# A change to a kernel

A Trainium2 kernel in Tile. Each change is traced through the code before it is run; then its result is given, and at the end why.

## The inputs

From the reference program:

~~~python
D_MODEL = 1024
BATCH = 1
SEQ = 1024
DEPTH = 2
N_MIXERS = 2
N_ATTN_LAYERS = (DEPTH + 1) // 2
N_SGU_LAYERS = DEPTH // 2
N_HEADS = 16
N_KV_HEADS = 4
HEAD_DIM = 64
Q_PER_KV = N_HEADS // N_KV_HEADS
WINDOW = 128
BLOCK = 128
Q_DIM = N_HEADS * HEAD_DIM
KV_DIM = N_KV_HEADS * HEAD_DIM
QKV_DIM = Q_DIM + 2 * KV_DIM
ALIBI_MAX_BIAS = 8.0
CHUNK = 128
SGU_HALF = 3 * D_MODEL
N_SGU_GROUPS = 8
SGU_GROUP_DIM = SGU_HALF // N_SGU_GROUPS
D_FF = 2816
CONV_WIDTH = 3
EPS = 1e-6
kernel_name = "hybrid_swa_sgu_convffn_trunk"
_drawn_inputs = setup_inputs
def setup_inputs(seed: int = 0) -> dict:
    key = jax.random.key(seed)
    ks = jax.random.split(key, 24)
    f32 = jnp.float32
    def nrm(k, shape, scale):
        return jax.random.normal(k, shape, f32) * scale
    nA, nB = N_ATTN_LAYERS, N_SGU_LAYERS
    return {
        "x": nrm(ks[0], (BATCH, SEQ, D_MODEL), 1.0),
        "attn_w_qkv": nrm(ks[1], (nA, D_MODEL, QKV_DIM), D_MODEL ** -0.5),
        "attn_b_qkv": nrm(ks[2], (nA, QKV_DIM), 0.02),
        "attn_sinks": nrm(ks[3], (nA, N_HEADS), 1.0),
        "attn_w_o": nrm(ks[4], (nA, Q_DIM, D_MODEL), Q_DIM ** -0.5),
        "attn_b_o": nrm(ks[5], (nA, D_MODEL), 0.02),
        "sgu_w_in": nrm(ks[6], (nB, D_MODEL, 2 * SGU_HALF), D_MODEL ** -0.5),
        "sgu_ln_g": 1.0 + nrm(ks[7], (nB, SGU_HALF), 0.05),
        "sgu_ln_b": nrm(ks[8], (nB, SGU_HALF), 0.02),
        "sgu_w_s": nrm(ks[9], (nB, N_SGU_GROUPS, CHUNK, CHUNK), CHUNK ** -0.5),
        "sgu_b_s": 1.0 + nrm(ks[10], (nB, N_SGU_GROUPS, CHUNK), 0.05),
        "sgu_w_out": nrm(ks[11], (nB, SGU_HALF, D_MODEL), SGU_HALF ** -0.5),
        "ffn_w_in": nrm(ks[12], (DEPTH, D_MODEL, 2 * D_FF), D_MODEL ** -0.5),
        "ffn_conv_w": nrm(ks[13], (DEPTH, CONV_WIDTH, D_FF), CONV_WIDTH ** -0.5),
        "ffn_conv_b": nrm(ks[14], (DEPTH, D_FF), 0.02),
        "ffn_w_out": nrm(ks[15], (DEPTH, D_FF, D_MODEL), D_FF ** -0.5),
        "norm_mix_pre": 1.0 + nrm(ks[16], (DEPTH, D_MODEL), 0.05),
        "norm_mix_post": 1.0 + nrm(ks[17], (DEPTH, D_MODEL), 0.05),
        "norm_ffn_pre": 1.0 + nrm(ks[18], (DEPTH, D_MODEL), 0.05),
        "norm_ffn_post": 1.0 + nrm(ks[19], (DEPTH, D_MODEL), 0.05),
    }
def setup_inputs(seed=0):
    import zlib
    import numpy as np
    out = dict(_drawn_inputs(seed))
    spreads = {}
    factors = {'sgu_ln_g': 3.713, 'sgu_ln_b': 21.816, 'ffn_conv_b': 3.548, 'sgu_b_s': 4.823}
    for name, (base, spread) in spreads.items():
        noise = np.random.default_rng([zlib.crc32(name.encode()), seed]).standard_normal(out[name].shape)
        drawn = base * np.exp(spread * noise) if base else spread * noise
        out[name] = __import__('jax').numpy.asarray(drawn.astype(out[name].dtype))
    for name, factor in factors.items():
        out[name] = (out[name] * factor).astype(out[name].dtype)
    return out
~~~

## The kernel

This version passes the check below. Parts that the changes do not touch are left out, as marked.

~~~python
from collections import deque
from contextlib import ExitStack
import concourse.bass as bass
import concourse.tile as tile
from concourse import mybir
from concourse.masks import make_identity
from concourse._compat import with_exitstack
F32 = mybir.dt.float32
F32R = mybir.dt.float32r
AF = mybir.ActivationFunctionType
ALU = mybir.AluOpType
P = 128
D = 1024
S = 1024
KC = D // P
NT = S // P
HALF = 512
NHEAD = 16
QD = 1024
KVD = 256
HD = 64
SGH = 3072
NG = 8
DFF = 2816
EPS = 1e-6
NEG = -1.0e30
GRP = 2
PLAIN_FFN = 1
PLAIN_V = 2
V = lambda nc: nc.vector
G = lambda nc: nc.gpsimd
EN = dict(t1=V, t2=V, t3=G, t4=G)
LOP = 3
@with_exitstack
def trunk_kernel(
    ctx: ExitStack,
    tc: tile.TileContext,
    x, w_qkv, b_qkv, sinks, w_o, b_o,
    sw_in, ln_g, ln_b, w_s, b_s, sw_out,
    fw_in, conv_w, conv_b, fw_out,
    n_mix_pre, n_mix_post, n_ffn_pre, n_ffn_post,
    out,
):
# ... lines 44 to 46 left out
    const = ctx.enter_context(tc.tile_pool(name="const", bufs=1))
    hp = ctx.enter_context(tc.tile_pool(name="hp", bufs=1))
    accp = ctx.enter_context(tc.tile_pool(name="accp", bufs=NT))
    rawp = ctx.enter_context(tc.tile_pool(name="rawp", bufs=2))
    wp = ctx.enter_context(tc.tile_pool(name="wp", bufs=8))
    tap = ctx.enter_context(tc.tile_pool(name="tap", bufs=8))
    work = ctx.enter_context(tc.tile_pool(name="work", bufs=3))
    xnp = ctx.enter_context(tc.tile_pool(name="xnp", bufs=4))
    gainp = ctx.enter_context(tc.tile_pool(name="gainp", bufs=1))
    tiny = ctx.enter_context(tc.tile_pool(name="tiny", bufs=4))
    dram = ctx.enter_context(tc.tile_pool(name="dram", bufs=1, space=bass.MemoryType.DRAM))
    psum = ctx.enter_context(tc.tile_pool(name="psum", bufs=4, space=bass.MemoryType.PSUM))
    pso = ctx.enter_context(tc.tile_pool(name="pso", bufs=2, space=bass.MemoryType.PSUM))
    pst = ctx.enter_context(tc.tile_pool(name="pst", bufs=2, space=bass.MemoryType.PSUM))
    def mm_bank():
        return psum.tile([P, HALF], F32, name="mm", tag="mm")
    def out_bank():
        return pso.tile([P, HALF], F32, name="ob", tag="ob")
    def tr_bank():
        return pst.tile([P, HALF], F32, name="tb", tag="tb")
    ident = const.tile([P, P], F32, name="ident")
    make_identity(nc, ident)
    mhalf = const.tile([P, NT], F32, name="mhalf")
    nc.gpsimd.memset(mhalf, -0.5)
    def columns(name, rows):
        stage = work.tile([P, D], F32, name="stage", tag="work")
        n = 0
        for r in rows:
            dst = stage[n:n + r.shape[0], :P]
            if len(r.shape) == 3:
                dst = dst.rearrange("r (i d) -> r i d", i=r.shape[1])
            nc.sync.dma_start(out=dst, in_=r)
            n += r.shape[0]
        t = mm_bank()
        nc.tensor.transpose(out=t[:, :n], in_=stage[:n, :P], identity=ident[:n, :n])
        sb = const.tile([P, n], F32, name=name)
        nc.scalar.copy(out=sb, in_=t[:, :n])
        return sb
    cws, lncols = [], []
    def bcast(name, row, n, pool):
        t = pool.tile([P, n], F32, name=name, tag=name)
        nc.sync.dma_start(out=t, in_=row.partition_broadcast(P))
        return t
    lo_turn = [0]
    def unit(src_aps, shape):
        raw = rawp.tile(shape, F32, name="raw", tag="raw")
        for sl, src in src_aps:
            nc.sync.dma_start(out=raw[sl], in_=src)
        hi = wp.tile(shape, F32R, name="whi", tag="w")
        lo = wp.tile(shape, F32R, name="wlo", tag="w")
        nc.scalar.copy(out=hi, in_=raw)
        lo_turn[0] += 1
        eng = nc.gpsimd if lo_turn[0] % LOP == 0 else nc.vector
        eng.tensor_tensor(out=lo, in0=raw, in1=hi.bitcast(F32), op=ALU.subtract)
        return hi, lo
    ALLS = (slice(None),)
    def in_unit(w, col):
        return unit([(ALLS, w[:, col:col + P].rearrange("(c p) n -> p c n", p=P))], [P, KC, P])
    def out_unit(src_aps):
        return unit(src_aps, [P, D])
    def passes(hi, lo, mhi, mlo):
        return ((hi, mhi), (hi, mlo), (lo, mhi))
    def in_proj(wu, h, half, parts=1):
        ps = mm_bank()
        m = HALF // parts
        for i in range(parts):
            cs = slice(i * m, (i + 1) * m)
            n = 0
            for k in range(KC):
                for a, b in passes(*wu, *h[half]):
                    nc.tensor.matmul(ps[:, cs], a[:, k, :], b[:, k, cs], start=n == 0, stop=n == 3 * KC - 1)
                    n += 1
        return ps
    def half_of(i):
        return slice(i * HALF, (i + 1) * HALF)
    def tok(t):
        return slice(t * P, (t + 1) * P)
    def split_act(pool, src, half_cols):
        hi = pool.tile([P, half_cols], F32R, name="ahi", tag="act")
        lo = pool.tile([P, half_cols], F32R, name="alo", tag="act")
        nc.scalar.copy(out=hi, in_=src)
        nc.vector.tensor_tensor(out=lo, in0=src, in1=hi.bitcast(F32), op=ALU.subtract)
        return hi, lo
    def rstd_of(ss, scale, n=1):
        r = tiny.tile([P, n], F32, name="rstd", tag="rstd")
        nc.gpsimd.tensor_scalar(out=r, in0=ss, scalar1=scale, scalar2=EPS, op0=ALU.mult, op1=ALU.add)
        nc.gpsimd.tensor_tensor(out=r, in0=r, in1=mhalf[:, :n], op=ALU.pow)
        return r
    def rms(src, junk):
        ss = tiny.tile([P, 1], F32, name="ss", tag="ss")
        if len(junk.shape) == 3:
            src = src.rearrange("p (k q) -> p k q", q=P)
        nc.scalar.activation(junk, src, AF.Square, accum_out=ss)
        return rstd_of(ss, 1.0 / D)
    def new_half(i):
        return (hp.tile([P, KC, HALF], F32R, name=f"hhi{i}", tag=f"hhi{i}"),
                hp.tile([P, KC, HALF], F32R, name=f"hlo{i}", tag=f"hlo{i}"))
    deferred = deque()
    def poke(keep=0):
        if len(deferred) > keep:
            deferred.popleft()()
    def flush(keep=0):
        while len(deferred) > keep:
            poke(keep)
    def new_xn():
        flush(3)
        return xnp.tile([P, D], F32, name="xn", tag="xn")
    def h_slots(h, t):
        if len(h) == t // 4:
            h.append(new_half(t // 4))
        return [a[:, :, tok(t % 4)] for a in h[t // 4]]
    def pre_norm(xt, xn, g, h, t):
        hhi, hlo = h_slots(h, t)
        r = rms(xt, hlo)
        nc.vector.scalar_tensor_tensor(out=xn, in0=xt, scalar=r, in1=g, op0=ALU.mult, op1=ALU.mult)
        def transposes():
            for q in range(2):
                tp = tr_bank().rearrange("p (k q) -> p k q", q=P)
                ks = slice(4 * q, 4 * q + 4)
                for k in range(4):
                    nc.tensor.transpose(out=tp[:, k, :], in_=xn[:, tok(4 * q + k)], identity=ident)
                nc.scalar.copy(out=hhi[:, ks], in_=tp)
                nc.vector.tensor_tensor(out=hlo[:, ks], in0=tp, in1=hhi.bitcast(F32)[:, ks], op=ALU.subtract)
        deferred.append(transposes)
    class Sub:
        def __init__(self, x_src, x_dst, g_post, g_pre, bias=None):
            self.x_src, self.x_dst = x_src, x_dst
            self.acc = [None] * NT
            self.bias = bias
            self.gpost = bcast("gpost", g_post, D, gainp)
            self.gpre = None if g_pre is None else bcast("gpre", g_pre, D, gainp)
            self.h = []
            self.banks = 0
        def bank(self):
            self.banks += 1
            return out_bank() if self.bias is not None or self.banks % 3 == 0 else mm_bank()
        def xtile(self, t):
            if self.gpre is not None:
                xt = work.tile([P, D], F32, name="xt", tag="work")
            else:
                if t % 4 == 0:
                    self.xh = [hp.tile([P, 2, D], F32, name="xh", tag=tag) for tag in
                               (("hhi0", "hlo0") if t == 0 else ("hhi1", "hlo1"))]
                xt = self.xh[t // 2 % 2][:, t % 2, :]
            nc.sync.dma_start(out=xt, in_=self.x_src[tok(t), :])
            return xt
        def add(self, chunks, t, last):
            first = self.acc[t] is None
            final = self.gpre is None
            if last:
                xt, y = self.xtile(t), new_xn()
                junk = new_xn() if final else h_slots(self.h, t)[0]
                ss = tiny.tile([P, 2], F32, name="ss2", tag="ss2")
            if first:
                self.acc[t] = accp.tile([P, D], F32, name="acc", tag="acc")
# ... lines 202 to 222 left out
            if last:
                ms = tiny.tile([P, 2], F32, name="ms", tag="ms")
# ... lines 225 to 228 left out
                r = tiny.tile([P, 1], F32, name="rstd", tag="rstd")
                nc.gpsimd.tensor_tensor(out=r, in0=ms[:, 1:2], in1=mhalf[:, :1], op=ALU.pow)
                for cs in ([half_of(0), half_of(1)] if final else [slice(0, D)]):
                    nc.vector.scalar_tensor_tensor(out=xt[:, cs], in0=y[:, cs], scalar=r, in1=xt[:, cs],
                                                   op0=ALU.mult, op1=ALU.add)
                    nc.sync.dma_start(out=self.x_dst[tok(t), cs], in_=xt[:, cs])
                if not final:
                    pre_norm(xt, y, self.gpre, self.h, t)
    def attention(x_src, x_dst, g_in, g_post, g_pre):
        with tc.tile_pool(name="attn", bufs=1) as ap, tc.tile_pool(name="attn2", bufs=2) as ap2, \
                tc.tile_pool(name="aact", bufs=4) as aact:
            h = []
            xts = []
            def load_x(t):
                xt = accp.tile([P, D], F32, name="x0", tag="acc")
                nc.sync.dma_start(out=xt, in_=x_src[tok(t), :])
                xts.append(xt)
            load_x(0)
            gin = bcast("gpre", g_in, D, gainp)
            load_x(1)
            pre_norm(xts[0], new_xn(), gin, h, 0)
            wv = [unit([(ALLS, w_qkv[0, half_of(kk), QD + KVD:].rearrange("(c p) n -> p c n", p=P))],
                       [P, 4, KVD]) for kk in range(2)]
            pre_norm(xts[1], new_xn(), gin, h, 1)
            vb = work.tile([P, D], F32, name="vb", tag="work")[:, :KVD]
            nc.sync.dma_start(out=vb, in_=b_qkv[0, QD + KVD:].partition_broadcast(P))
            qrow = b_qkv[0, 0:QD].rearrange("(p i r d) -> p r i d", p=2, i=2, r=4)
            cols = columns("att_cols", [b_qkv[0, QD:QD + KVD].rearrange("(c d) -> c d", d=P)] +
                           [qrow[p] for p in range(2)])
            kb = ap.tile([P, 2], F32, name="kb")
            nc.vector.tensor_scalar(out=kb, in0=cols[:, 0:2], scalar1=HD ** -0.5, scalar2=None, op0=ALU.mult)
            sk = bcast("sk", sinks[0], NHEAD, ap)
            dist = ap.tile([P, 2 * P], F32, name="dist")
            nc.gpsimd.iota(dist, pattern=[[-1, 2 * P]], base=P, channel_multiplier=1,
                           allow_small_or_imprecise_dtypes=True)
            nc.gpsimd.affine_select(out=dist, in_=dist, compare_op=ALU.is_ge, fill=-NEG, base=P,
                                    pattern=[[-1, 2 * P]], channel_multiplier=1)
            nc.gpsimd.affine_select(out=dist, in_=dist, compare_op=ALU.is_ge, fill=-NEG, base=-1,
                                    pattern=[[1, 2 * P]], channel_multiplier=-1)
            vt2 = [tap.tile([P, 4, KVD], F32, name="vt", tag="ta") for _ in range(2)]
            vt = [vt2[t // 4][:, t % 4, :] for t in range(NT)]
            def v_proj(t):
                ps = mm_bank()
                hhi, hlo = h[t // 4]
                sl = tok(t % 4)
                n = 0
                for k in range(KC):
                    for a, b in passes(hhi, hlo, *wv[k // 4]):
                        nc.tensor.matmul(ps[:, :KVD], a[:, k, sl], b[:, k % 4, :], start=n == 0, stop=n == 23)
                        n += 1
                nc.vector.tensor_tensor(out=vt[t], in0=ps[:, :KVD], in1=vb, op=ALU.add)
            kz = [[tap.tile([P, 2, HALF], F32R, name="kz", tag="ta") for _ in range(2)] for _ in range(2)]
            for halves in kz:
                for z in halves:
                    for i in range(2):
                        nc.gpsimd.memset(z.bitcast(F32)[(1 - i) * HD:(2 - i) * HD, i, :], 0.0)
            ku, qu, qt = {}, {}, {}
            qs = [tap.tile([P, 2, HALF], F32R, name="qt", tag="ta") for _ in range(2)]
            def heads(c):
                return 8 * (c // 4) + c % 4, 8 * (c // 4) + 4 + c % 4
            def k_proj(p, half):
                if half == 0:
                    ku[p] = in_unit(w_qkv[0], QD + p * P)
                ps = in_proj(ku[p], h, half)
                kt = ap.tile([P, HALF], F32, name="kt")
                nc.scalar.activation(kt, ps, AF.Identity, bias=kb[:, p:p + 1], scale=HD ** -0.5)
                khi, klo = kz[half]
                for i in range(2):
                    rows = slice(i * HD, (i + 1) * HD)
                    nc.scalar.copy(out=khi[rows, i, :], in_=kt[rows])
                    nc.vector.tensor_tensor(out=klo[rows, i, :], in0=kt[rows], in1=khi.bitcast(F32)[rows, i, :],
                                            op=ALU.subtract)
            def q_proj(c, half):
                if half == 0:
                    qu[c] = unit([((slice(None), slice(None), slice(i * HD, (i + 1) * HD)),
                                   w_qkv[0, :, hd * HD:(hd + 1) * HD].rearrange("(c p) n -> p c n", p=P))
                                  for i, hd in enumerate(heads(c))], [P, KC, P])
                ps = in_proj(qu[c], h, half)
                qhi, qlo = qs[half][:, 0, :], qs[half][:, 1, :]
                nc.scalar.activation(qhi, ps, AF.Identity, bias=cols[:, 2 + c:3 + c])
                nc.vector.scalar_tensor_tensor(out=qlo, in0=ps, scalar=cols[:, 2 + c:3 + c], in1=qhi.bitcast(F32),
                                               op0=ALU.add, op1=ALU.subtract)
                qt[c, half] = qhi, qlo
            def keys0(b, n):
                return P if 2 * b + n == 0 else 0
            bias, kept = {}, {}
            def scores(c, b):
                p, r = c // 4, c % 4
                if b == 0:
                    bias[c] = ap2.tile([P, 2, 2 * P], F32, name="bias")
                    for i in range(2):
                        nc.vector.tensor_scalar(out=bias[c][:, i, :], in0=dist,
                                                scalar1=-(2.0 ** (-8.0 * (heads(c)[i] + 1) / NHEAD)),
                                                scalar2=None, op0=ALU.mult)
                sp = [tr_bank().rearrange("p (i k) -> p i k", i=2) for _ in range(2)]
                for n in range(2):
                    t = 2 * b + n
                    blocks = [kb for kb in (t - 1, t) if kb >= 0]
                    runs = [[kb] for kb in blocks] if t == 4 else [blocks]
                    for run in runs:
                        k0 = (run[0] - t + 1) * P
                        out_cols = sp[n][:, :, k0:k0 + P * len(run)]
                        key_cols = slice(run[0] % 4 * P, run[0] % 4 * P + P * len(run))
                        ms = passes(*qt[c, b // 2], *kz[run[0] // 4])
                        for m, (q, k) in enumerate(ms):
                            nc.tensor.matmul(out_cols, q[:, tok(t % 4)], k[:, :, key_cols],
                                             start=m == 0, stop=m == len(ms) - 1)
                pr = xnp.tile([P, D], F32, name="pr", tag="xn").rearrange("p (i n k) -> p i n k", i=2, n=2)
                mx = tiny.tile([P, 2, 2], F32, name="mx", tag="mx")
                for i in range(2):
                    for n in range(2):
                        k0 = keys0(b, n)
                        nc.vector.tensor_tensor_reduce(
                            out=pr[:, i, n, k0:], in0=sp[n][:, i, k0:], in1=bias[c][:, i, k0:],
                            op0=ALU.add, op1=ALU.max, scale=1.0, scalar=NEG, accum_out=mx[:, i, n:n + 1])
                skb = sk[:, 8 * p + r:8 * p + r + 5:4].unsqueeze(2).broadcast_to([P, 2, 2])
                nm = tiny.tile([P, 2, 2], F32, name="nm", tag="nm")
                nc.vector.tensor_tensor(out=mx, in0=mx, in1=skb, op=ALU.max)
                nc.vector.tensor_scalar(out=nm, in0=mx, scalar1=-1.0, scalar2=None, op0=ALU.mult)
                es = tiny.tile([P, 2, 2], F32, name="es", tag="es")
                nc.vector.tensor_tensor(out=es, in0=skb, in1=mx, op=ALU.subtract)
                den = tiny.tile([P, 2, 2], F32, name="den", tag="den")
                nc.scalar.activation(es, es, AF.Exp)
                for i in range(2):
                    for n in range(2):
                        k0 = keys0(b, n)
                        nc.scalar.activation(pr[:, i, n, k0:], pr[:, i, n, k0:], AF.Exp,
                                             bias=nm[:, i, n:n + 1], accum_out=den[:, i, n:n + 1])
                nc.vector.tensor_tensor(out=den, in0=den, in1=es, op=ALU.add)
                nc.vector.reciprocal(out=den, in_=den)
                for i in range(2):
                    for n in range(2):
                        k0 = keys0(b, n)
                        nc.vector.tensor_scalar(out=pr[:, i, n, k0:], in0=pr[:, i, n, k0:],
                                                scalar1=den[:, i, n:n + 1], scalar2=None, op0=ALU.mult)
                return pr
            def values(c, b, pr):
                p = c // 4
                pt = work.tile([P, D], F32, name="pt", tag="work").rearrange("p (n k i q) -> p n k i q", n=2, k=2, i=2)
# ... lines 368 to 375 left out
                for n in range(2):
                    k0 = keys0(b, n) // P
                    for kb in range(k0, 2):
                        nc.tensor.matmul(po[:, n], vt[2 * b + n - 1 + kb][:, p * P:(p + 1) * P],
                                         pt[:, n, kb], start=kb == k0, stop=kb == 1)
                if c % 2 == 0:
                    if b == 0:
                        kept[c] = [wp.tile([P, NT, P], F32R, name="akept", tag="w") for _ in range(2)]
                    ahi, alo = (a[:, 2 * b:2 * b + 2, :] for a in kept[c])
                else:
                    ahi = aact.tile([P, 2, P], F32R, name="ahi", tag="act")
                    alo = aact.tile([P, 2, P], F32R, name="alo", tag="act")
                for i in range(2):
                    rows = slice(i * HD, (i + 1) * HD)
                    nc.scalar.copy(out=ahi[rows], in_=po[rows, :, i, :])
                    nc.vector.tensor_tensor(out=alo[rows], in0=po[rows, :, i, :], in1=ahi.bitcast(F32)[rows],
                                            op=ALU.subtract)
                return ahi, alo
            for t in range(2, NT):
                load_x(t)
            for t in range(NT):
                if t + 2 < NT:
                    pre_norm(xts[t + 2], new_xn(), gin, h, t + 2)
                poke()
                v_proj(t)
                if t % 4 == 3:
                    k_proj(0, t // 4)
                    q_proj(0, t // 4)
            cws.extend(columns(f"cw{i}", [conv_w[i].rearrange("k (c d) -> (k c) d", d=P),
                                          conv_b[i].rearrange("(c d) -> c d", d=P)]) for i in range(2))
            lncols.append(columns("lncol", [v[0].rearrange("(c d) -> c d", d=P) for v in (ln_g, ln_b)]))
            sub = Sub(x_src, x_dst, g_post, g_pre, bias=b_o[0])
            items = [(c, b) for c in range(8) for b in range(NT // 2)]
            probs, acts, wo = {}, {}, {}
            LAG = 1
            for i in range(len(items) + LAG + 1):
                if i < len(items):
                    c, b = items[i]
                    probs[i] = scores(c, b)
                    if c == 3 and b >= 2:
                        k_proj(1, b - 2)
                    if c < 7 and b % 2 == 1:
                        q_proj(c + 1, b // 2)
                j = i - LAG
                if 0 <= j < len(items):
                    acts[j] = values(*items[j], probs.pop(j))
                j -= 1
                if 0 <= j < len(items):
                    c, b = items[j]
                    if b == 0:
                        wo[c] = out_unit([((slice(n * HD, (n + 1) * HD),), w_o[0, hd * HD:(hd + 1) * HD, :])
                                          for n, hd in enumerate(heads(c))])
                    ahi, alo = acts.pop(j)
                    if c % 2 == 0:
                        continue
# ... lines 431 to 437 left out
    H4 = KC // 2
    def sub_(out, a, b, eng=None):
        (eng or nc.vector).tensor_tensor(out=out, in0=a, in1=b, op=ALU.subtract)
    def add_(out, a, b, eng=None):
        (eng or nc.vector).tensor_tensor(out=out, in0=a, in1=b, op=ALU.add)
    class Blocks:
        def __init__(self, h):
            self.h = h
            self.t = {}
        def steps(self):
            (h0, l0), (h1, l1) = self.h
            def f(t):
                return t.bitcast(F32)
            for name, pool, tag in (("T2", tap, "ta"), ("T1", tap, "ta"), ("T3", accp, "acc"), ("T4", accp, "acc")):
                self.t[name] = [[pool.tile([P, 2, HALF], F32R, name=name, tag=tag) for _ in range(2)]
                                for _ in range(2)]
            def split(name, q, t):
                hi, lo = (x[q] for x in self.t[name])
                nc.scalar.copy(out=hi, in_=t)
                sub_(lo, t, f(hi), EN.get('l'+name[1], V)(nc))
            def temp():
                return work.tile([P, 2, HALF], F32, name="tsum", tag="work")
            for q in range(2):
                ka, kb = slice(2 * q, 2 * q + 2), slice(H4 + 2 * q, H4 + 2 * q + 2)
                t3 = temp()
                sub_(t3, f(h1)[:, kb], f(h1)[:, ka], EN['t3'](nc))
                add_(t3, t3, f(l1)[:, kb], EN['t3'](nc))
                sub_(t3, t3, f(l1)[:, ka], EN['t3'](nc))
                yield
                t1 = temp()
                sub_(t1, f(h1)[:, ka], f(h0)[:, ka], EN['t1'](nc))
                add_(t1, t1, f(l1)[:, ka], EN['t1'](nc))
                yield
                sub_(t1, t1, f(l0)[:, ka], EN['t1'](nc))
                yield
                t2 = temp()
                sub_(t2, f(h1)[:, kb], t1, EN['t2'](nc))
                yield
                add_(t2, t2, f(l1)[:, kb], EN['t2'](nc))
                split("T2", q, t2)
                split("T1", q, t1)
                yield
                split("T3", q, t3)
                yield
                t4 = temp()
                sub_(t4, f(h0)[:, kb], t2, EN['t4'](nc))
                yield
                add_(t4, t4, f(l0)[:, kb], EN['t4'](nc))
                split("T4", q, t4)
                yield
        def __getitem__(self, name):
            if name in self.t:
                hi, lo = self.t[name]
                return lambda k: (hi[k // 2][:, k % 2, :], lo[k // 2][:, k % 2, :])
            half, k0 = {"B11": (0, 0), "B21": (0, H4), "B12": (1, 0), "B22": (1, H4)}[name]
            hi, lo = self.h[half]
            return lambda k: (hi[:, k0 + k, :], lo[:, k0 + k, :])
    TERMS = (("A11", "B11"), ("S2", "T2"), ("A12", "B21"), ("S1", "T1"), ("S3", "T3"), ("S4", "B22"), ("A22", "T4"))
    def weight_sums(a11, a12, a21, a22, s1, s2, s3, s4, split):
        first = split(a11)
        add_(s1, a21, a22)
        sub_(s2, s1, a11)
        out = [first, split(s2), split(a12), split(s1)]
        sub_(s3, a11, a21)
        out.append(split(s3))
        sub_(s4, a12, s2)
        out.append(split(s4))
        out.append(split(a22))
        return out
    def split_eng():
        lo_turn[0] += 1
        return nc.gpsimd if lo_turn[0] % LOP == 0 else nc.vector
    def pair_unit(w, c0, c1):
        raws = []
        for col in (c0, c1):
            raw = rawp.tile([P, KC, P], F32, name="raw", tag="raw")
            nc.sync.dma_start(out=raw, in_=w[:, col:col + P].rearrange("(c p) n -> p c n", p=P))
            raws.append(raw)
        sa = xnp.tile([P, 2, H4, P], F32, name="sums", tag="xn")
        sb = xnp.tile([P, 2, H4, P], F32, name="sums", tag="xn")
        def split(src):
            t = wp.tile([P, 2, H4, P], F32R, name="wsum", tag="w")
            nc.scalar.copy(out=t[:, 0], in_=src)
            sub_(t[:, 1], src, t.bitcast(F32)[:, 0], split_eng())
            return t
        return weight_sums(raws[0][:, :H4], raws[0][:, H4:], raws[1][:, :H4], raws[1][:, H4:],
                           sa[:, 0], sa[:, 1], sb[:, 0], sb[:, 1], split)
# ... lines 525 to 527 left out
        nc.scalar.copy(out=p1, in_=a)
# ... lines 529 to 547 left out
    def pair_chain(ws, blocks, out):
        def product(wsum, name):
            def go(bank, first):
                n = 0
                for k in range(H4):
                    for x, y in passes(wsum[:, 0, k, :], wsum[:, 1, k, :], *blocks[name](k)):
                        nc.tensor.matmul(bank, x, y, start=first and n == 0, stop=n == 3 * H4 - 1,
                                         skip_group_check=True)
                        n += 1
            return go
        pu = gainp.tile([P, 2, HALF], F32, name="pu", tag="gpost")
        u2 = gainp.tile([P, 2, HALF], F32, name="u2", tag="gpre")[:, 0]
        a, b, c = out_bank(), mm_bank(), mm_bank()
        yield from chain([product(w, t[1]) for w, t in zip(ws, TERMS)], pu[:, 0], u2, pu[:, 1], a, b, c, out)
    def out_phase(nchunk, ad, w_out, make_sub):
        sub = make_sub()
        groups = [range(j, min(j + GRP, nchunk)) for j in range(0, nchunk, GRP)]
        def chunk(j, tiles=None):
            res = []
            for n, src in enumerate((ad[j], w_out[tok(j), :])):
                raw = rawp.tile([P, D], F32, name="raw", tag="raw")
                nc.sync.dma_start(out=raw, in_=src)
                if tiles is None:
                    pool, tag = ((tap, "ta"), (wp, "w"))[n]
                    hi, lo = (pool.tile([P, D], F32R, name="ohl", tag=tag) for _ in range(2))
# ... lines 573 to 578 left out
        def tile_(units, t, last):
            sub.add([(ahi[:, tok(t)], alo[:, tok(t)], whi, wlo) for ahi, alo, whi, wlo in units], t, last)
# ... lines 581 to 585 left out
        for g, group in enumerate(groups[-3:]):
            if g == 0:
                spare = [hp.tile([P, 4, D], F32R, name="spare", tag=tag) for tag in ("hhi1", "hlo1")]
# ... lines 589 to 597 left out
        return sub.h
    def run(gen, *background):
        for _ in gen:
            poke()
            for b in background:
                next(b, None)
    def ffn(layer, h, make_sub):
        nfc = DFF // P
        ad = dram.tile([nfc, P, S], F32, name=f"ad{layer}")
        cw = cws[layer]
        gu, uu, gs = {}, {}, {}
        def tap_w(k, j):
            return cw[:, k * nfc + j:k * nfc + j + 1]
        def new_gs(j):
            gs[j] = gsp.tile([P, 2 + S], F32, name="gs")
            nc.gpsimd.memset(gs[j][:, 0:2], 0.0)
        def conv(j, cv, t0, n):
            nc.scalar.activation(cv, gs[j][:, 2 + t0:2 + t0 + n], AF.Copy, scale=tap_w(2, j))
            for k in (1, 0):
                nc.vector.scalar_tensor_tensor(out=cv, in0=gs[j][:, k + t0:k + t0 + n], scalar=tap_w(k, j),
                                               in1=cv, op0=ALU.mult, op1=ALU.add)
            nc.scalar.activation(cv, cv, AF.Gelu_apprx_tanh, bias=tap_w(3, j))
        with tc.tile_pool(name="gsp", bufs=2) as gsp, tc.tile_pool(name="cvp", bufs=3) as cvp:
            def part(j, half, parts):
# ... lines 622 to 628 left out
                cv = cvp.tile([P, HALF], F32, name="cv")
# ... lines 630 to 645 left out
            for j in range(2 * PLAIN_FFN, nfc, 2):
                cv = {}
                def g_out(i, jj, ps, rest):
                    dst = gs[j + i][:, 2 + jj * HALF:2 + (jj + 1) * HALF]
                    if rest is None:
                        nc.scalar.copy(out=dst, in_=ps)
                    else:
                        add_(dst, ps, rest)
                    if i != jj:
                        cv[i] = work.tile([P, S], F32, name="cv", tag="work")
                        conv(j + i, cv[i], 0, S)
                def u_out(i, jj, ps, rest):
                    dst = cv[i][:, half_of(jj)]
                    if rest is not None:
                        add_(rest, ps, rest)
                        ps = rest
                    nc.vector.tensor_tensor(out=dst, in0=ps, in1=dst, op=ALU.mult)
                    if i != jj:
                        nc.sync.dma_start(out=ad[j + i], in_=cv[i])
                gw = pair_unit(fw_in[layer], j * P, (j + 1) * P)
                new_gs(j)
                new_gs(j + 1)
                run(pair_chain(gw, blocks, g_out))
                uw = pair_unit(fw_in[layer], DFF + j * P, DFF + (j + 1) * P)
                run(pair_chain(uw, blocks, u_out))
        return out_phase(nfc, ad, fw_out[layer], make_sub)
    def sgu(h, make_sub):
        nb = SGH // HALF
        nj = SGH // P
        vd = dram.tile([S, SGH], F32, name="vd")
        ad = dram.tile([nj, P, S], F32, name="ads")
        mv = const.tile([P, NT, 2], F32, name="mv")
        rv = const.tile([P, NT], F32, name="rv")
        NQ = HALF // 2
        with tc.tile_pool(name="vsp", bufs=2) as vsp, tc.tile_pool(name="vst", bufs=1) as vst:
            st = vst.tile([P, NT, 2 * nb, 6], F32, name="st")
            blocks = None
            for n in range(PLAIN_V):
                wu = []
                for k2 in range(KC // 2):
                    wu.append(unit([(ALLS, sw_in[0, 2 * k2 * P:(2 * k2 + 2) * P, SGH + n * HALF:SGH + (n + 1) * HALF]
                                     .rearrange("(c p) n -> p c n", p=P))], [P, 2, HALF]))
                    if n:
                        if k2 == 0:
                            banks = [mm_bank() for _ in range(4)] + [out_bank() for _ in range(2)] + \
                                [tr_bank() for _ in range(2)]
                        v_part(h, wu[-1], banks, k2, range(NT))
                        for _ in range(6):
                            next(bs, None)
# ... lines 695 to 706 left out
                for t in range(NT):
                    vs = vsp.tile([P, HALF], F32, name="vs")
# ... lines 709 to 713 left out
            def raw_block(n, i, k, pool, tag):
                t = pool.tile([P, H4, NQ], F32, name="rawv", tag=tag)
                c = SGH + n * HALF + i * NQ
                nc.sync.dma_start(out=t, in_=sw_in[0, half_of(k), c:c + NQ].rearrange("(c p) n -> p c n", p=P))
                return t
            def split(src):
                hi = wp.tile([P, H4, NQ], F32R, name="vhi", tag="w")
                lo = wp.tile([P, H4, NQ], F32R, name="vlo", tag="w")
                nc.scalar.copy(out=hi, in_=src)
                sub_(lo, src, hi.bitcast(F32), split_eng())
                return hi, lo
            for n in range(PLAIN_V, nb):
# ... lines 726 to 729 left out
                sums = [work.tile([P, H4, NQ], F32, name="sums", tag="work") for _ in range(4)]
                ws = weight_sums(a11, a12, a21, a22, *sums, split)
                def product(w, name):
                    def go(bank, first):
                        for r in range(2):
                            for q in range(2):
                                m = 0
                                for k in range(H4):
                                    bh, bl = (x[:, tok(2 * r + q)] for x in blocks[name](k))
                                    for x, y in passes(bh, bl, w[0][:, k, :], w[1][:, k, :]):
                                        nc.tensor.matmul(bank[r][:, q * NQ:(q + 1) * NQ], x, y,
                                                         start=first and q == 0 and m == 0, stop=m == 3 * H4 - 1,
                                                         skip_group_check=True)
                                        m += 1
                    return go
                def v_out(r, i, jj, ps, rest):
                    if rest is None:
                        rest = vsp.tile([P, HALF], F32, name="vs")
# ... lines 748 to 761 left out
                p1 = vsp.tile([P, 2, HALF], F32, name="p1")
                u2 = gainp.tile([P, 2, HALF], F32, name="u2", tag="gpost")
                u4 = gainp.tile([P, 2, HALF], F32, name="u4", tag="gpre")
                go = [product(w, t[1]) for w, t in zip(ws, TERMS)]
                def each(f):
                    for r in range(2):
                        f(r)
# ... lines 769 to 786 left out
        with tc.tile_pool(name="sgu", bufs=1) as sp, tc.tile_pool(name="wsp", bufs=2) as wsp, \
                tc.tile_pool(name="vnp", bufs=3) as vnp, tc.tile_pool(name="sgp", bufs=3) as sgp:
            lncol = lncols[0]
            ones = sp.tile([P, P], F32, name="ones")
            nc.gpsimd.memset(ones, 1.0)
            def group_weights(g):
                bs = wsp.tile([P, P], F32, name="bs")
                nc.sync.dma_start(out=bs, in_=b_s[0, g].partition_broadcast(P))
                ws = wsp.tile([P, P], F32, name="ws")
# ... lines 796 to 800 left out
                wst = wsp.tile([P, P], F32, name="wst")
# ... lines 802 to 804 left out
                rs = wsp.tile([P, P], F32, name="rs")
# ... lines 806 to 808 left out
            def need(j):
                for g in range(j // 3, (min(j + 1, nj - 1)) // 3 + 1):
                    if g not in gws:
                        gws[g] = group_weights(g)
            def needs(j):
                yield
                need(j)
                yield
            need(0)
            for j in range(0, nj, 2):
                ws = pair_unit(sw_in[0], j * P, (j + 1) * P)
                ut = {}
                for i in range(2):
                    wst, rs, bs = gws[(j + i) // 3]
                    tb[i] = sgp.tile([P, P], F32, name="tb")
                    nc.vector.scalar_tensor_tensor(out=tb[i], in0=rs, scalar=lncol[:, nj + j + i:nj + j + i + 1],
                                                   in1=bs, op0=ALU.mult, op1=ALU.add)
                def v_norm(i, jj):
                    vn = vnp.tile([P, 4, P], F32, name="vn")
                    nc.sync.dma_start(out=vn, in_=vd[half_of(jj), tok(j + i)].rearrange("(t p) d -> p t d", p=P))
                    for t in range(4):
                        tt = 4 * jj + t
                        nc.gpsimd.tensor_scalar(out=vn[:, t, :], in0=vn[:, t, :], scalar1=mv[:, tt, 0:1],
                                                scalar2=rv[:, tt:tt + 1], op0=ALU.subtract, op1=ALU.mult)
                    return vn
                def u_out(i, jj, ps, rest):
                    if i not in ut:
                        ut[i] = work.tile([P, S], F32, name="ut", tag="work")
# ... lines 837 to 853 left out
    def v_part(h, wu, banks, k2, tiles):
        for t in tiles:
            hhi, hlo = h[t // 4]
            for kk in range(2):
                k = 2 * k2 + kk
                for m, (a, b) in enumerate(passes(hhi, hlo, *wu)):
                    nc.tensor.matmul(banks[t], a[:, k, tok(t % 4)], b[:, kk, :], start=k == 0 and m == 0,
                                     stop=k == KC - 1 and m == 2)
    xs = [dram.tile([S, D], F32, name=f"xs{i}") for i in range(3)]
# ... lines 863 to 866 left out
_INS = ["x", "attn_w_qkv", "attn_b_qkv", "attn_sinks", "attn_w_o", "attn_b_o",
# ... lines 868 to 870 left out
_OUT = (1, S, D)
def kernel(**inputs):
# ... lines 873 to 877 left out
    for name in _INS:
        a = _np.ascontiguousarray(inputs[name])
        arrays[f"in_{name}"] = a
        args.append(nc.dram_tensor(f"in_{name}", a.shape, mybir.dt.from_np(a.dtype), kind="ExternalInput").ap())
    args.append(nc.dram_tensor("out_x", _OUT, F32, kind="ExternalOutput").ap())
# ... lines 883 to 887 left out
~~~

## The check

Each version is built for the chip and then run in the instruction-level simulator with its race detector on. The run must end, and the outputs must be finite and agree with the reference within bounds. A version can fail by a data race, a semaphore race, a deadlock, NaN or inf, wrong values, a read of memory that it has not written, or a refusal by the build. The simulator fills memory that was never written with NaN and refuses most reads of bytes that still belong to an earlier tile. Tile gives a tile its slot at its first write; tiles of one tag take their slots in the order in which the code first writes them, while other ready work may be reordered; a deadlock over slots is found when the kernel is built.

## Change 1, to the kernel above

~~~diff
--- before.py
+++ after.py
@@ -27,10 +27,6 @@
 GRP = 2
 PLAIN_FFN = 1
 PLAIN_V = 2
-V = lambda nc: nc.vector
-G = lambda nc: nc.gpsimd
-EN = dict(t1=V, t2=V, t3=G, t4=G)
-LOP = 3
 @with_exitstack
 def trunk_kernel(
     ctx: ExitStack,
@@ -88,6 +84,9 @@
         nc.sync.dma_start(out=t, in_=row.partition_broadcast(P))
         return t
     lo_turn = [0]
+    def split_eng():
+        lo_turn[0] += 1
+        return nc.gpsimd if lo_turn[0] % 3 == 0 else nc.vector
     def unit(src_aps, shape):
         raw = rawp.tile(shape, F32, name="raw", tag="raw")
         for sl, src in src_aps:
@@ -95,9 +94,7 @@
         hi = wp.tile(shape, F32R, name="whi", tag="w")
         lo = wp.tile(shape, F32R, name="wlo", tag="w")
         nc.scalar.copy(out=hi, in_=raw)
-        lo_turn[0] += 1
-        eng = nc.gpsimd if lo_turn[0] % LOP == 0 else nc.vector
-        eng.tensor_tensor(out=lo, in0=raw, in1=hi.bitcast(F32), op=ALU.subtract)
+        split_eng().tensor_tensor(out=lo, in0=raw, in1=hi.bitcast(F32), op=ALU.subtract)
         return hi, lo
     ALLS = (slice(None),)
     def in_unit(w, col):
@@ -121,12 +118,6 @@
         return slice(i * HALF, (i + 1) * HALF)
     def tok(t):
         return slice(t * P, (t + 1) * P)
-    def split_act(pool, src, half_cols):
-        hi = pool.tile([P, half_cols], F32R, name="ahi", tag="act")
-        lo = pool.tile([P, half_cols], F32R, name="alo", tag="act")
-        nc.scalar.copy(out=hi, in_=src)
-        nc.vector.tensor_tensor(out=lo, in0=src, in1=hi.bitcast(F32), op=ALU.subtract)
-        return hi, lo
     def rstd_of(ss, scale, n=1):
         r = tiny.tile([P, n], F32, name="rstd", tag="rstd")
         nc.gpsimd.tensor_scalar(out=r, in0=ss, scalar1=scale, scalar2=EPS, op0=ALU.mult, op1=ALU.add)
@@ -243,14 +234,17 @@
                 xt = accp.tile([P, D], F32, name="x0", tag="acc")
                 nc.sync.dma_start(out=xt, in_=x_src[tok(t), :])
                 xts.append(xt)
+            def v_weights(kk):
+                return unit([(ALLS, w_qkv[0, half_of(kk), QD + KVD:].rearrange("(c p) n -> p c n", p=P))],
+                            [P, 4, KVD])
             load_x(0)
+            wv = [v_weights(0)]
             gin = bcast("gpre", g_in, D, gainp)
+            pre_norm(xts[0], new_xn(), gin, h, 0)
+            wv.append(v_weights(1))
             load_x(1)
-            pre_norm(xts[0], new_xn(), gin, h, 0)
-            wv = [unit([(ALLS, w_qkv[0, half_of(kk), QD + KVD:].rearrange("(c p) n -> p c n", p=P))],
-                       [P, 4, KVD]) for kk in range(2)]
             pre_norm(xts[1], new_xn(), gin, h, 1)
-            vb = work.tile([P, D], F32, name="vb", tag="work")[:, :KVD]
+            vb = ap.tile([P, KVD], F32, name="vb")
             nc.sync.dma_start(out=vb, in_=b_qkv[0, QD + KVD:].partition_broadcast(P))
             qrow = b_qkv[0, 0:QD].rearrange("(p i r d) -> p r i d", p=2, i=2, r=4)
             cols = columns("att_cols", [b_qkv[0, QD:QD + KVD].rearrange("(c d) -> c d", d=P)] +
@@ -277,13 +271,11 @@
                         nc.tensor.matmul(ps[:, :KVD], a[:, k, sl], b[:, k % 4, :], start=n == 0, stop=n == 23)
                         n += 1
                 nc.vector.tensor_tensor(out=vt[t], in0=ps[:, :KVD], in1=vb, op=ALU.add)
-            kz = [[tap.tile([P, 2, HALF], F32R, name="kz", tag="ta") for _ in range(2)] for _ in range(2)]
-            for halves in kz:
-                for z in halves:
-                    for i in range(2):
-                        nc.gpsimd.memset(z.bitcast(F32)[(1 - i) * HD:(2 - i) * HD, i, :], 0.0)
-            ku, qu, qt = {}, {}, {}
+            keys = [[tap.tile([P, S], F32R, name="keys", tag="ta") for _ in range(2)] for _ in range(2)]
+            ku, qu = {}, {}
             qs = [tap.tile([P, 2, HALF], F32R, name="qt", tag="ta") for _ in range(2)]
+            def side(i):
+                return slice(i * HD, (i + 1) * HD)
             def heads(c):
                 return 8 * (c // 4) + c % 4, 8 * (c // 4) + 4 + c % 4
             def k_proj(p, half):
@@ -292,23 +284,30 @@
                 ps = in_proj(ku[p], h, half)
                 kt = ap.tile([P, HALF], F32, name="kt")
                 nc.scalar.activation(kt, ps, AF.Identity, bias=kb[:, p:p + 1], scale=HD ** -0.5)
-                khi, klo = kz[half]
+                cs = half_of(half)
                 for i in range(2):
-                    rows = slice(i * HD, (i + 1) * HD)
-                    nc.scalar.copy(out=khi[rows, i, :], in_=kt[rows])
-                    nc.vector.tensor_tensor(out=klo[rows, i, :], in0=kt[rows], in1=khi.bitcast(F32)[rows, i, :],
+                    own, other = side(i), side(1 - i)
+                    khi, klo = keys[i]
+                    nc.scalar.copy(out=khi[own, cs], in_=kt[own])
+                    nc.vector.tensor_tensor(out=klo[own, cs], in0=kt[own], in1=khi.bitcast(F32)[own, cs],
                                             op=ALU.subtract)
+                    for z in keys[i]:
+                        z = z.bitcast(F32)
+                        nc.sync.dma_start(out=z[other, cs], in_=z[own, cs])
             def q_proj(c, half):
                 if half == 0:
                     qu[c] = unit([((slice(None), slice(None), slice(i * HD, (i + 1) * HD)),
                                    w_qkv[0, :, hd * HD:(hd + 1) * HD].rearrange("(c p) n -> p c n", p=P))
                                   for i, hd in enumerate(heads(c))], [P, KC, P])
                 ps = in_proj(qu[c], h, half)
-                qhi, qlo = qs[half][:, 0, :], qs[half][:, 1, :]
-                nc.scalar.activation(qhi, ps, AF.Identity, bias=cols[:, 2 + c:3 + c])
-                nc.vector.scalar_tensor_tensor(out=qlo, in0=ps, scalar=cols[:, 2 + c:3 + c], in1=qhi.bitcast(F32),
-                                               op0=ALU.add, op1=ALU.subtract)
-                qt[c, half] = qhi, qlo
+                lo = ap2.tile([P, HALF], F32R, name="qlo")
+                for i in range(2):
+                    own, other = side(i), side(1 - i)
+                    q = qs[half][:, i, :]
+                    nc.scalar.activation(q[own], ps[own], AF.Identity, bias=cols[own, 2 + c:3 + c])
+                    nc.vector.scalar_tensor_tensor(out=lo[own], in0=ps[own], scalar=cols[own, 2 + c:3 + c],
+                                                   in1=q.bitcast(F32)[own], op0=ALU.add, op1=ALU.subtract)
+                    nc.sync.dma_start(out=q.bitcast(F32)[other], in_=lo.bitcast(F32)[own])
             def keys0(b, n):
                 return P if 2 * b + n == 0 else 0
             bias, kept = {}, {}
@@ -323,23 +322,18 @@
                 sp = [tr_bank().rearrange("p (i k) -> p i k", i=2) for _ in range(2)]
                 for n in range(2):
                     t = 2 * b + n
-                    blocks = [kb for kb in (t - 1, t) if kb >= 0]
-                    runs = [[kb] for kb in blocks] if t == 4 else [blocks]
-                    for run in runs:
-                        k0 = (run[0] - t + 1) * P
-                        out_cols = sp[n][:, :, k0:k0 + P * len(run)]
-                        key_cols = slice(run[0] % 4 * P, run[0] % 4 * P + P * len(run))
-                        ms = passes(*qt[c, b // 2], *kz[run[0] // 4])
-                        for m, (q, k) in enumerate(ms):
-                            nc.tensor.matmul(out_cols, q[:, tok(t % 4)], k[:, :, key_cols],
-                                             start=m == 0, stop=m == len(ms) - 1)
+                    seen = slice(max(t - 1, 0) * P, (max(t - 1, 0) + 2) * P)
+                    for i in range(2):
+                        for m, k in enumerate(keys[i]):
+                            nc.tensor.matmul(sp[n][:, i, :], qs[b // 2][:, i, tok(t % 4)], k[:, seen],
+                                             start=m == 0, stop=m == 1)
                 pr = xnp.tile([P, D], F32, name="pr", tag="xn").rearrange("p (i n k) -> p i n k", i=2, n=2)
                 mx = tiny.tile([P, 2, 2], F32, name="mx", tag="mx")
                 for i in range(2):
                     for n in range(2):
                         k0 = keys0(b, n)
                         nc.vector.tensor_tensor_reduce(
-                            out=pr[:, i, n, k0:], in0=sp[n][:, i, k0:], in1=bias[c][:, i, k0:],
+                            out=pr[:, i, n, k0:], in0=sp[n][:, i, :2 * P - k0], in1=bias[c][:, i, k0:],
                             op0=ALU.add, op1=ALU.max, scale=1.0, scalar=NEG, accum_out=mx[:, i, n:n + 1])
                 skb = sk[:, 8 * p + r:8 * p + r + 5:4].unsqueeze(2).broadcast_to([P, 2, 2])
                 nm = tiny.tile([P, 2, 2], F32, name="nm", tag="nm")
@@ -393,7 +387,7 @@
                 return ahi, alo
             for t in range(2, NT):
                 load_x(t)
-            for t in range(NT):
+            def token_tile(t):
                 if t + 2 < NT:
                     pre_norm(xts[t + 2], new_xn(), gin, h, t + 2)
                 poke()
@@ -401,6 +395,9 @@
                 if t % 4 == 3:
                     k_proj(0, t // 4)
                     q_proj(0, t // 4)
+            first_tiles = (range(NT - 1), (NT - 1,))
+            for t in first_tiles[0]:
+                token_tile(t)
             cws.extend(columns(f"cw{i}", [conv_w[i].rearrange("k (c d) -> (k c) d", d=P),
                                           conv_b[i].rearrange("(c d) -> c d", d=P)]) for i in range(2))
             lncols.append(columns("lncol", [v[0].rearrange("(c d) -> c d", d=P) for v in (ln_g, ln_b)]))
@@ -411,6 +408,9 @@
             for i in range(len(items) + LAG + 1):
                 if i < len(items):
                     c, b = items[i]
+                    if 0 < i < len(first_tiles):
+                        for t in first_tiles[i]:
+                            token_tile(t)
                     probs[i] = scores(c, b)
                     if c == 3 and b >= 2:
                         k_proj(1, b - 2)
@@ -454,35 +454,35 @@
             def split(name, q, t):
                 hi, lo = (x[q] for x in self.t[name])
                 nc.scalar.copy(out=hi, in_=t)
-                sub_(lo, t, f(hi), EN.get('l'+name[1], V)(nc))
+                sub_(lo, t, f(hi))
             def temp():
                 return work.tile([P, 2, HALF], F32, name="tsum", tag="work")
             for q in range(2):
                 ka, kb = slice(2 * q, 2 * q + 2), slice(H4 + 2 * q, H4 + 2 * q + 2)
                 t3 = temp()
-                sub_(t3, f(h1)[:, kb], f(h1)[:, ka], EN['t3'](nc))
-                add_(t3, t3, f(l1)[:, kb], EN['t3'](nc))
-                sub_(t3, t3, f(l1)[:, ka], EN['t3'](nc))
+                sub_(t3, f(h1)[:, kb], f(h1)[:, ka], nc.gpsimd)
+                add_(t3, t3, f(l1)[:, kb], nc.gpsimd)
+                sub_(t3, t3, f(l1)[:, ka], nc.gpsimd)
                 yield
                 t1 = temp()
-                sub_(t1, f(h1)[:, ka], f(h0)[:, ka], EN['t1'](nc))
-                add_(t1, t1, f(l1)[:, ka], EN['t1'](nc))
-                yield
-                sub_(t1, t1, f(l0)[:, ka], EN['t1'](nc))
+                sub_(t1, f(h1)[:, ka], f(h0)[:, ka])
+                add_(t1, t1, f(l1)[:, ka])
+                yield
+                sub_(t1, t1, f(l0)[:, ka])
                 yield
                 t2 = temp()
-                sub_(t2, f(h1)[:, kb], t1, EN['t2'](nc))
-                yield
-                add_(t2, t2, f(l1)[:, kb], EN['t2'](nc))
+                sub_(t2, f(h1)[:, kb], t1)
+                yield
+                add_(t2, t2, f(l1)[:, kb])
                 split("T2", q, t2)
                 split("T1", q, t1)
                 yield
                 split("T3", q, t3)
                 yield
                 t4 = temp()
-                sub_(t4, f(h0)[:, kb], t2, EN['t4'](nc))
-                yield
-                add_(t4, t4, f(l0)[:, kb], EN['t4'](nc))
+                sub_(t4, f(h0)[:, kb], t2, nc.gpsimd)
+                yield
+                add_(t4, t4, f(l0)[:, kb], nc.gpsimd)
                 split("T4", q, t4)
                 yield
         def __getitem__(self, name):
@@ -504,9 +504,6 @@
         out.append(split(s4))
         out.append(split(a22))
         return out
-    def split_eng():
-        lo_turn[0] += 1
-        return nc.gpsimd if lo_turn[0] % LOP == 0 else nc.vector
     def pair_unit(w, c0, c1):
         raws = []
         for col in (c0, c1):
@@ -679,7 +676,6 @@
         NQ = HALF // 2
         with tc.tile_pool(name="vsp", bufs=2) as vsp, tc.tile_pool(name="vst", bufs=1) as vst:
             st = vst.tile([P, NT, 2 * nb, 6], F32, name="st")
-            blocks = None
             for n in range(PLAIN_V):
                 wu = []
                 for k2 in range(KC // 2):
~~~

### Trace

1. The diff, hunk by hunk.
   - `V`, `G`, `EN`, `LOP` are removed. `split_eng` moves up with a literal 3, and `unit` calls it.
   - `split_act` is removed.
   - Prologue: weight units, `gin` and `load_x(1)` are reordered (tags "raw", "w", "gpre", "acc"). `vb` leaves tag "work" for pool `ap`, [P, 256].
   - `kz` becomes four `keys` tiles [P, 1024] F32R, tag "ta". The memsets go. `k_proj` adds SBUF-to-SBUF DMAs.
   - `q_proj` stores hi and lo in opposite partition halves of `qs`, through a new `ap2` tile `qlo`.
   - `scores`: two matmuls per (n, i) over `seen`. `in0` is now indexed `:2 * P - k0`.
   - Token tile 7 moves into the items loop at i = 1.
   - Blocks: engine lookups become literals. `blocks = None` goes in `sgu`.

2. Names. `split_eng` is defined before `unit` and still serves `pair_unit` and `split`. The old `EN.get('l'+name[1], V)` found no 'l' key, so it gave vector, which is the default of `sub_`. t1 and t2 stay on vector, t3 and t4 on gpsimd. `blocks` must be bound in the omitted lines of the PLAIN_V loop, beside `bs`, which printed code reads at n = 1. Those lines are not shown and are not guessed at. No printed line reads the None.

3. Is the score algebra intact? For side i, `q[own]` holds qhi, and `dma_start(out=q.bitcast(F32)[other], in_=lo.bitcast(F32)[own])` puts qlo in the other 64 partitions. Both halves of `keys[i][0]` hold khi, and both halves of `keys[i][1]` hold klo. Contracting 128 rows with khi gives qhi·khi + qlo·khi, and with klo gives qhi·klo + qlo·klo. That is the old three terms plus the tiny lo·lo term. The own rows for i = 1 are 64–127, where `kt` and `ps` carry the second head, so heads do not mix.

4. Is any key byte read before it is written? `k_proj(0, 0)` runs at tile 3 and fills columns 0–511 in both halves: own by ScalarE and VectorE, other by the DMA over the same `cs`. `scores(0, 0)` reads 0–255 for t = 0 and for t = 1. `k_proj(0, 1)` runs in `token_tile(7)` at i = 1. Item (0, 2) reads 384–639 at t = 4, and t = 7 reads 768–1023, both after that. Every read is covered.

5. First block alignment. For b = 0, n = 0, k0 is 128, so `sp[n][:, i, :128]` holds keys 0–127 and meets `bias[c][:, i, 128:]`, the diagonal block. For other t, k0 is 0 and columns are (t-1)·128 onward, as before. Columns 128–255 of the t = 0 product go unread. The shapes agree at 128 and at 256.

6. Overwrites of K. After `scores(3, 2)`, `k_proj(1, 0)` rewrites columns 0–511; item (3, 3) reads 640–1023 only. `k_proj(1, 1)` follows `scores(3, 3)`. For Q, `q_proj(c+1, 0)` comes after b = 1 and `q_proj(c+1, 1)` after b = 3, while b//2 picks the half. Tile tracks the reads and writes on these tiles, DMAs included, so the order in the code is enforced by semaphores.

7. PSUM. `sp[n]` is one 2 KiB bank with two groups of 256 columns. The i = 1 group's start clears the bank's written-bits, which the Trainium skill's PSUM page says leaves data untouched. The i = 0 group had already ended with m = 1, so nothing adds to it afterwards.

8. Operand rules. Engine slices start at partition 0 or 64 and match between inputs. In `scalar_tensor_tensor`, `ps[own]` is PSUM, and `q` and `cols` share start partitions. Each DMA is F32 to F32 through bitcasts, so there is no cast on the sync queue. Is an F32R operand filled through an F32 view acceptable to the build? The bytes come from F32R-written tiles, and the earlier memsets also wrote an F32 view. No printed rule concerns DMA here, and the Trainium skill does not say; a small doubt remains.

9. Does delaying tile 7 break slots or pending transposes? Two are queued before the loop; each tile up to t = 5 pushes one and pops one. After tile 6 only xn7 is pending. `scores(0, 0)` takes `pr` from tag "xn": xn4–xn7 sit in slots 0–3, so `pr` takes slot 0, whose xn4 was transposed at tile 4. At i = 1 `poke()` transposes xn7, then `v_proj(7)` and `k_proj(0, 1)` read it. The transposes need "tb" banks, freed by the reduces already issued in `scores(0, 0)`. No cycle forms.

10. Tag "w": wv takes 4, ku[0] 2, qu[0] 2, all eight. The next tiles are qu[1] at i = 1 and then `kept[0]`, both after `v_proj(7)` frees the wv slots. Tag "ta": 2 vt + 4 keys + 2 qs = 8. Tag "acc": x0 tiles are finished by `pre_norm` at tile 5, before `sub.add`. "gpre": `gin` has its last read at tile 5, before `Sub`. `vb` no longer holds a "work" slot.

11. Space, as growth is 1024 + 4096 bytes. Main pools: hp 65536, accp 32768, rawp 8192, wp 32768, tap 32768, work 12288, xnp 16384, gainp 8192, total 208896. const is about 1600 and tiny about 1024. Attention: kb 32, sk 64, dist 1024, kt 2048, vb 1024; ap2 4096 + 4096; aact 4096; sum 16480. The total is about 228000, against 229376 (224 KiB).
    The usual 16 KiB scratch cannot be deducted here: the passing V phase already needs vs 4096 + p1 8192 + st 2304 = 14592, about 226112 in all. Thus the printed sum fits with roughly 1.4 KiB left. Tiles in omitted lines, such as the bias use in `add`, cannot be counted.

12. The weight units before `load_x(1)` use two "raw" slots in turn, each read by its own copy and subtract. `wv` has both entries before `v_proj(0)`. This order closes.

13. Weighing. No certain fault appears. The riskiest new access is the matmul reading the DMA-filled halves of `keys` and `qs`; it is closed by `dma_start(out=z[other, cs], in_=z[own, cs])` and its `q` counterpart, which cover every byte read. The remaining risk is a build refusal over space or F32R producers. The forecast is a pass.

Verdict before the run: it passes the check (chance of passing: 82 in 100).

### Result

The version passed the check.

## Why change 1 passed

A near version deadlocked:

~~~text
DeadlockException: Deadlock detected!
Tile bias_1381 (needed by I-1382, InstTensorScalarPtr from kernel.py::326) is waiting for a slot of tag 'bias' (without tag= or offset=, a tile's tag is its name) of pool 'attn2' (bufs=2); all of that tag's slots are held by bias_1005, bias_533.
Tile raw_1096 (needed by I-1097, InstDMACopy from kernel.py::95) is waiting for a slot of tag 'raw' (without tag= or offset=, a tile's tag is its name) of pool 'rawp' (bufs=2); all of that tag's slots are held by raw_649, raw_911.
[cut]
~~~

From that version to this one (the hunks that bear on the fault; 9 others are left out):

~~~diff
--- before.py
+++ after.py
@@ -28,9 +28,4 @@
 PLAIN_FFN = 1
 PLAIN_V = 2
-V = lambda nc: nc.vector
-G = lambda nc: nc.gpsimd
-EN = dict(t1=V, t2=V, t3=G, t4=G)
-LOP = 3
-FT = ([0, 1, 2, 3, 4], [5], [6, 7])
 @with_exitstack
 def trunk_kernel(
@@ -403,5 +396,5 @@
                     k_proj(0, t // 4)
                     q_proj(0, t // 4)
-            first_tiles = FT
+            first_tiles = (range(NT - 1), (NT - 1,))
             for t in first_tiles[0]:
                 token_tile(t)
~~~

The easiest place to break is the move of token tiles into the items loop. Tag "w" has eight slots: four for `wv`, two for `ku[0]`, two for `qu[0]`. At i = 1 `q_proj(c + 1, b // 2)` builds `qu[1]`, which needs a `wv` slot. `first_tiles = (range(NT - 1), (NT - 1,))` puts `token_tile(7)` ahead of it in the same trip, so the last `v_proj` can free `wv`.

The near version had `FT = ([0, 1, 2, 3, 4], [5], [6, 7])`. Tiles 6 and 7 came at i = 2, after `q_proj(1, 0)`. `qu[1]` waited for `wv`. The last readers of `wv`, `v_proj(6)` and `v_proj(7)`, each needed an "mm" bank, first written after the one of `q_proj(1, 0)`, which waited for `qu[1]`: a cycle. The rule, first writes of one tag in code order, comes from the stated check.

The message fits. Likely raw_649 is `qu[1]`, raw_911 `wo[0]`, and raw_1096 `qu[2]`. bias_533 and bias_1005 are likely c = 0 and c = 1: `scores(0, 2)` lacks `k_proj(0, 1)`, so bias_1381 waits. The message does not print the "w" wait, and the part after [cut] is unseen. The build found this deadlock, so nothing reached a chip.

The trace in hindsight. The forecast was right. Step 10 decided it: eight "w" slots filled, with `qu[1]` and `kept[0]` after `v_proj(7)`. Step 9 covered the pending transposes. The recounts hold: 208896 for the main pools, 16480 for attention, about 228000 in all, and 2 + 4 + 2 = 8 for "ta".

Step 13 named the DMA-filled halves as riskiest, while the near run broke on the ordering in step 10. The pass settles, for this checker, the doubts on F32R operands filled by DMA (step 8) and on space (step 11). Step 2 rested on left-out lines for the binding of `blocks`, and step 11 could not count tiles in left-out lines.

To carry over. When producer work is moved into a later loop, check for each full tag that the last reader of the old tiles comes in code order before the first write that needs their slot, or at least does not itself wait for work behind that write. Include the PSUM bank order that ties that reader to the waiting work.
